# Moving the value differences and their hi/lo split from the attention phase into the convolution and gate phase, staged through a DRAM scratch

A Trainium2 kernel in Tile, reviewed for correctness before it was run.

## The reference

~~~python
import math
import jax, jax.numpy as jnp
from jax import lax
import numpy as np
D_MODEL = 1024
BATCH = 1
SEQ = 1024
DEPTH = 1
MEM_LEN = 256
RMS_EPS = 1e-6
SB_HEADS = 16
SB_HEAD_DIM = 64
SB_WIDTH = SB_HEADS * SB_HEAD_DIM
SB_BLOCK = 128
SSM_EXPAND = 2
SSM_INNER = SSM_EXPAND * D_MODEL
SSM_HEAD_DIM = 64
SSM_HEADS = SSM_INNER // SSM_HEAD_DIM
SSM_GROUPS = 4
SSM_STATE = 128
SSM_CONV = 4
SSM_CHUNK = 128
SSM_CONV_DIM = SSM_INNER + 2 * SSM_GROUPS * SSM_STATE
XA_HEADS = 4
XA_HEAD_DIM = D_MODEL // XA_HEADS
FFN_HIDDEN = ((8 * D_MODEL + 767) // 768) * 256
IN_SIZES = (SB_WIDTH, SB_WIDTH, SB_WIDTH, SSM_INNER, SSM_CONV_DIM, SSM_HEADS, D_MODEL, D_MODEL)
IN_WIDTH = 3 * SB_WIDTH + SSM_INNER + SSM_CONV_DIM + SSM_HEADS + 2 * D_MODEL
kernel_name = "hybrid_stickbreak_ssd_gated_block"
def _split(a, sizes):
    idx = tuple(int(i) for i in np.cumsum(sizes)[:-1])
    return jnp.split(a, idx, axis=-1)
def rms_norm(x, g):
    xf = x.astype(jnp.float32)
    y = xf * lax.rsqrt(jnp.mean(xf * xf, axis=-1, keepdims=True) + RMS_EPS)
    return (y * g.astype(jnp.float32)).astype(x.dtype)
def stick_breaking_attention(q, k, v):
    bsz, seq = q.shape[0], q.shape[1]
    qf = jnp.swapaxes(q.astype(jnp.float32), 1, 2) * (SB_HEAD_DIM ** -0.5)
    kf = jnp.swapaxes(k.astype(jnp.float32), 1, 2)
    vf = jnp.swapaxes(v.astype(jnp.float32), 1, 2)
    outs = []
    for blk in range(seq // SB_BLOCK):
        t0 = blk * SB_BLOCK
        t1 = t0 + SB_BLOCK
        z = jnp.einsum('bhtd,bhsd->bhts', qf[:, :, t0:t1], kf[:, :, :t1])
        causal = jnp.arange(t1)[None, :] < (t0 + jnp.arange(SB_BLOCK))[:, None]
        log_1mb = jnp.where(causal, jax.nn.log_sigmoid(-z), 0.0)
        tail = lax.cumsum(log_1mb, axis=3, reverse=True)
        w = jnp.where(causal, jnp.exp(z + tail), 0.0)
        outs.append(jnp.einsum('bhts,bhsd->bhtd', w, vf[:, :, :t1]))
    o = jnp.concatenate(outs, axis=2)
    return jnp.swapaxes(o, 1, 2).reshape(bsz, seq, SB_WIDTH)
def ssd_chunked(x, dt, a, bm, cm):
    b, l, h, p = x.shape
    g, n = bm.shape[2], bm.shape[3]
    e = h // g
    c = l // SSM_CHUNK
    xc = (x * dt[..., None]).reshape(b, c, SSM_CHUNK, g, e, p)
    a_dt = (dt * a).reshape(b, c, SSM_CHUNK, g, e).transpose(0, 1, 3, 4, 2)
    a_cs = jnp.cumsum(a_dt, axis=-1)
    bc = bm.reshape(b, c, SSM_CHUNK, g, n)
    cc = cm.reshape(b, c, SSM_CHUNK, g, n)
    tril = jnp.tril(jnp.ones((SSM_CHUNK, SSM_CHUNK), dtype=bool))
    decay = jnp.exp(jnp.where(tril, a_cs[..., :, None] - a_cs[..., None, :], -jnp.inf))
    cb = jnp.einsum('bclgn,bcsgn->bcgls', cc, bc)
    y_diag = jnp.einsum('bcgls,bcgels,bcsgep->bclgep', cb, decay, xc)
    decay_to_end = jnp.exp(a_cs[..., -1:] - a_cs)
    states = jnp.einsum('bclgn,bcgel,bclgep->bcgepn', bc, decay_to_end, xc)
    chunk_decay = jnp.exp(a_cs[..., -1])
    def step(prev, inp):
        st, dec = inp
        return prev * dec[..., None, None] + st, prev
    init = jnp.zeros((b, g, e, p, n), dtype=states.dtype)
    _, prev_states = lax.scan(step, init, (jnp.moveaxis(states, 1, 0), jnp.moveaxis(chunk_decay, 1, 0)))
    prev_states = jnp.moveaxis(prev_states, 0, 1)
    y_off = jnp.einsum('bclgn,bcgepn,bcgel->bclgep', cc, prev_states, jnp.exp(a_cs))
    return (y_diag + y_off).reshape(b, l, h, p)
def ssd_branch(z, xbc, dt_raw, conv_w, conv_b, dt_bias, a_log, d_skip, g_norm):
    bsz, seq = xbc.shape[0], xbc.shape[1]
    xbc = lax.conv_general_dilated(
        xbc, conv_w[:, None, :].astype(xbc.dtype), window_strides=(1,),
        padding=[(SSM_CONV - 1, 0)], dimension_numbers=('NWC', 'WIO', 'NWC'),
        feature_group_count=SSM_CONV_DIM)
    xbc = jax.nn.silu(xbc.astype(jnp.float32) + conv_b.astype(jnp.float32))
    xs, bm, cm = _split(xbc, (SSM_INNER, SSM_GROUPS * SSM_STATE, SSM_GROUPS * SSM_STATE))
    dt = jax.nn.softplus(dt_raw.astype(jnp.float32) + dt_bias.astype(jnp.float32))
    a = -jnp.exp(a_log.astype(jnp.float32))
    xh = xs.reshape(bsz, seq, SSM_HEADS, SSM_HEAD_DIM)
    y = ssd_chunked(xh, dt, a,
                    bm.reshape(bsz, seq, SSM_GROUPS, SSM_STATE),
                    cm.reshape(bsz, seq, SSM_GROUPS, SSM_STATE))
    y = y + d_skip.astype(jnp.float32)[:, None] * xh
    y = y.reshape(bsz, seq, SSM_INNER) * jax.nn.silu(z.astype(jnp.float32))
    yg = y.reshape(bsz, seq, SSM_GROUPS, SSM_INNER // SSM_GROUPS)
    yg = yg * lax.rsqrt(jnp.mean(yg * yg, axis=-1, keepdims=True) + RMS_EPS)
    return yg.reshape(bsz, seq, SSM_INNER) * g_norm.astype(jnp.float32)
def memory_cross_attention(h, mem_n, w_xq, w_xkv, w_xo):
    bsz, seq = h.shape[0], h.shape[1]
    q = (h @ w_xq).reshape(bsz, seq, XA_HEADS, XA_HEAD_DIM)
    k, v = _split(mem_n @ w_xkv, (D_MODEL, D_MODEL))
    k = k.reshape(bsz, MEM_LEN, XA_HEADS, XA_HEAD_DIM)
    v = v.reshape(bsz, MEM_LEN, XA_HEADS, XA_HEAD_DIM)
    s = jnp.einsum('bshd,bmhd->bhsm', q.astype(jnp.float32), k.astype(jnp.float32)) * (XA_HEAD_DIM ** -0.5)
    p = jax.nn.softmax(s, axis=-1)
    o = jnp.einsum('bhsm,bmhd->bshd', p, v.astype(jnp.float32)).reshape(bsz, seq, D_MODEL)
    return o.astype(h.dtype) @ w_xo
def swiglu(h, w_gu, w_down):
    gate, up = _split(h @ w_gu, (FFN_HIDDEN, FFN_HIDDEN))
    return (jax.nn.silu(gate) * up) @ w_down
def setup_inputs(seed: int = 0) -> dict:
    key = jax.random.key(seed)
    ks = jax.random.split(key, 32)
    f32 = jnp.float32
    def dense(k, shape, fan_in):
        return jax.random.normal(k, shape, f32) * (fan_in ** -0.5)
    def gain(k, shape):
        return 1.0 + 0.02 * jax.random.normal(k, shape, f32)
    dt0 = jnp.exp(jax.random.uniform(ks[5], (DEPTH, SSM_HEADS), f32,
                                     minval=math.log(1e-3), maxval=math.log(1e-1)))
    dt_bias = dt0 + jnp.log(-jnp.expm1(-dt0))
    a_log = jnp.log(jax.random.uniform(ks[6], (DEPTH, SSM_HEADS), f32, minval=1.0, maxval=16.0))
    return {
        "x": jax.random.normal(ks[0], (BATCH, SEQ, D_MODEL), f32),
        "mem": jax.random.normal(ks[1], (BATCH, MEM_LEN, D_MODEL), f32),
        "g_pre_mix": gain(ks[2], (DEPTH, D_MODEL)),
        "w_in": dense(ks[3], (DEPTH, D_MODEL, IN_WIDTH), D_MODEL),
        "conv_w": dense(ks[4], (DEPTH, SSM_CONV, SSM_CONV_DIM), SSM_CONV),
        "conv_b": 0.01 * jax.random.normal(ks[7], (DEPTH, SSM_CONV_DIM), f32),
        "dt_bias": dt_bias,
        "a_log": a_log,
        "d_skip": 1.0 + 0.1 * jax.random.normal(ks[8], (DEPTH, SSM_HEADS), f32),
        "g_ssm_norm": gain(ks[9], (DEPTH, SSM_INNER)),
        "w_br_att": dense(ks[10], (DEPTH, SB_WIDTH, D_MODEL), SB_WIDTH),
        "w_br_ssm": dense(ks[11], (DEPTH, SSM_INNER, D_MODEL), SSM_INNER),
        "w_mix_out": dense(ks[12], (DEPTH, D_MODEL, D_MODEL), D_MODEL),
        "g_post_mix": gain(ks[13], (DEPTH, D_MODEL)),
        "g_pre_xa": gain(ks[14], (DEPTH, D_MODEL)),
        "g_mem": gain(ks[15], (DEPTH, D_MODEL)),
        "w_xq": dense(ks[16], (DEPTH, D_MODEL, D_MODEL), D_MODEL),
        "w_xkv": dense(ks[17], (DEPTH, D_MODEL, 2 * D_MODEL), D_MODEL),
        "w_xo": dense(ks[18], (DEPTH, D_MODEL, D_MODEL), D_MODEL),
        "g_post_xa": gain(ks[19], (DEPTH, D_MODEL)),
        "g_pre_ffn": gain(ks[20], (DEPTH, D_MODEL)),
        "w_gu": dense(ks[21], (DEPTH, D_MODEL, 2 * FFN_HIDDEN), D_MODEL),
        "w_down": dense(ks[22], (DEPTH, FFN_HIDDEN, D_MODEL), FFN_HIDDEN),
        "g_post_ffn": gain(ks[23], (DEPTH, D_MODEL)),
    }
def reference(x, mem, g_pre_mix, w_in, conv_w, conv_b, dt_bias, a_log, d_skip, g_ssm_norm,
              w_br_att, w_br_ssm, w_mix_out, g_post_mix, g_pre_xa, g_mem, w_xq, w_xkv, w_xo,
              g_post_xa, g_pre_ffn, w_gu, w_down, g_post_ffn):
    bsz, seq = x.shape[0], x.shape[1]
    for l in range(DEPTH):
        h = rms_norm(x, g_pre_mix[l])
        q, k, v, z, xbc, dt_raw, ga, gs = _split(h @ w_in[l], IN_SIZES)
        o_att = stick_breaking_attention(
            q.reshape(bsz, seq, SB_HEADS, SB_HEAD_DIM),
            k.reshape(bsz, seq, SB_HEADS, SB_HEAD_DIM),
            v.reshape(bsz, seq, SB_HEADS, SB_HEAD_DIM)).astype(x.dtype)
        o_ssm = ssd_branch(z, xbc, dt_raw, conv_w[l], conv_b[l], dt_bias[l], a_log[l],
                           d_skip[l], g_ssm_norm[l]).astype(x.dtype)
        merged = jax.nn.sigmoid(ga) * (o_att @ w_br_att[l]) + jax.nn.sigmoid(gs) * (o_ssm @ w_br_ssm[l])
        x = x + rms_norm(merged @ w_mix_out[l], g_post_mix[l])
        h = rms_norm(x, g_pre_xa[l])
        mem_n = rms_norm(mem, g_mem[l])
        x = x + rms_norm(memory_cross_attention(h, mem_n, w_xq[l], w_xkv[l], w_xo[l]), g_post_xa[l])
        h = rms_norm(x, g_pre_ffn[l])
        x = x + rms_norm(swiglu(h, w_gu[l], w_down[l]), g_post_ffn[l])
    return x
_drawn_inputs = setup_inputs
def setup_inputs(seed=0):
    import zlib
    import numpy as np
    out = dict(_drawn_inputs(seed))
    spreads = {}
    factors = {'conv_b': 6.044,
     'g_ssm_norm': 4.316,
     'g_post_mix': 3.446,
     'g_pre_xa': 4.465,
     'g_mem': 3.002,
     'g_post_xa': 12.957,
     'g_pre_ffn': 11.753,
     'g_post_ffn': 23.603}
    for name, (base, spread) in spreads.items():
        noise = np.random.default_rng([zlib.crc32(name.encode()), seed]).standard_normal(out[name].shape)
        drawn = base * np.exp(spread * noise) if base else spread * noise
        out[name] = __import__('jax').numpy.asarray(drawn.astype(out[name].dtype))
    for name, factor in factors.items():
        out[name] = (out[name] * factor).astype(out[name].dtype)
    return out
~~~

## The kernel before

This version passed the check below.

Parts that the change does not touch are left out, as marked.

~~~python
from contextlib import ExitStack
import concourse.bass as bass
import concourse.tile as tile
from concourse import mybir
from concourse.masks import make_identity
from concourse._compat import with_exitstack
F32 = mybir.dt.float32
F32R = mybir.dt.float32r
BF16 = mybir.dt.bfloat16
AF = mybir.ActivationFunctionType
ALU = mybir.AluOpType
PSUM = bass.MemoryType.PSUM
DRAM = bass.MemoryType.DRAM
P = 128
S = 1024
D = 1024
KT = D // P
NCH = S // P
HALF = 512
EPS = 1e-6
C_Q, C_K, C_V, C_Z = 0, 1024, 2048, 3072
C_X, C_DT, C_GA = 5120, 8192, 8224
NH, HD = 16, 64
NG, GH = 4, 8
FFN = 2816
NF = FFN // P
ML = 256
FILL_LEFT, FILL_RIGHT = 96, 224
BIG, FAR = 3.0e38, -(2.0 ** 120)
@with_exitstack
def hybrid_block(ctx, tc, a, out, dbg=None):
    nc = tc.nc
    V, A, G, T = nc.vector, nc.scalar, nc.gpsimd, nc.tensor
    def pool(stack, name, bufs=1, space=None, side=None):
        kw = {} if space is None else {"space": space}
        if side is not None:
            kw["side"] = side
        if space is not DRAM:
            kw["reuse_waits"] = "tile"
        return stack.enter_context(tc.tile_pool(name=name, bufs=bufs, **kw))
    uid = [0]
    def mk(pl, shape, dt, tag, bufs=None):
        uid[0] += 1
        kw = {} if bufs is None else {"bufs": bufs}
        return pl.tile(shape, dt, tag=tag, name=f"{tag}_{uid[0]}", **kw)
    dram = pool(ctx, "scratch", 1, DRAM)
    def scr(name, shape, dt=F32):
        return dram.tile(shape, dt, tag=name, name=name)
    x_in, w_in = a["x"][0], a["w_in"][0]
    xs_d = [scr(f"xs_d{g}", [S, HALF]) for g in range(NG)]
    zs_d = scr("zs_d", [S, 2048])
    bf_d = scr("bf_d", [NG, P, S])
    cf_d = scr("cf_d", [NG, P, S])
    bt_d = [scr(f"bt_d{g}", [S, P]) for g in range(NG)]
    v_d = scr("v_d", [S + 1, D])
    g_d = scr("g_d", [2 * D, S])
    o_d = scr("o_d", [D, S])
    sum_d = scr("sum_d", [2, 32, S])
    key_d = scr("key_d", [2, 32, S])
    end_d = scr("end_d", [1, NCH, 32])
    dt_d = scr("dt_d", [32, S])
    hb_d = [scr(f"hb_d{i}", [P, 4, HALF]) for i in range(2)]
    kT_d = scr("kT_d", [P, KT, ML])
    vx_d = scr("vx_d", [ML, D])
    gu_d = scr("gu_d", [FFN, S])
    x2_d = scr("x2_d", [S, D])
    x3_d = scr("x3_d", [S, D])
    u_d = scr("u_d", [4, P, HALF])
    dts_d = scr("dts_d", [2, P, S // 4])
    turn = [0]
    def hi_sb(o, i, eng=None):
        if eng is None:
            turn[0] += 1
            eng = "pa"[turn[0] % 2]
        if eng == "p":
            G.tensor_scalar(o, i, 1.0, 0.0, ALU.mult, ALU.add)
        elif eng == "v":
            V.tensor_copy(o, i)
        else:
            A.activation(o, i, AF.Copy)
    def lo_of(o, i, hi, eng=V):
        eng.tensor_tensor(o, i, hi.bitcast(F32), ALU.subtract)
    def mm3(ps, sh, sl, mh, ml, start, stop):
        first = T.matmul(ps, sh, mh, start=start, stop=False)
        T.matmul(ps, sh, ml, start=False, stop=False)
        T.matmul(ps, sl, mh, start=False, stop=stop)
        return first
    def load_split(wp, src, shape, rb=3, eng=None):
        raw = mk(wp, shape, F32, "wraw", bufs=rb)
        nc.sync.dma_start(raw, src)
        hi = mk(wp, shape, F32R, "whi")
        lo = mk(wp, shape, F32R, "wlo")
        hi_sb(hi, raw, eng)
        lo_of(lo, raw, hi)
        return hi, lo
    def colblock(w, c0, n=P):
        return w[:, c0:c0 + n].rearrange("(k p) f -> p k f", p=P)
    cp = pool(ctx, "const")
# ... lines 99 to 102 left out
    def columns(pp, tag, sp, stag):
# ... lines 104 to 107 left out
        for nm, n in (("conv_b", 24), ("g_ssm_norm", 16)):
            nc.sync.dma_start(prm[1][rows[nm]:rows[nm] + n, :], a[nm][0].rearrange("(f p) -> f p", p=P))
        for i, t in enumerate(prm):
            ps = mk(pp, [P, 4, P], F32, tag)[:, 0]
            T.transpose(ps, t, ident)
# ... lines 113 to 136 left out
    def pre_norm(psp, xt, yt, gbc, outs):
        ms = mk(stats, [P, 1], F32, "ms")
        A.activation(yt, xt, AF.Square, scale=D ** -0.5, accum_out=ms)
        V.scalar_tensor_tensor(yt, xt, rstd_of(ms), gbc, ALU.mult, ALU.mult)
        for kh, (hi, lo) in enumerate(outs):
            pt = mk(psp, [P, 4, P], F32, "tr")
            for k in range(4):
# ... lines 144 to 150 left out
    def winograd_weights(rawp, sfp, swp, loads, pool_ops=0):
# ... lines 152 to 163 left out
        both = {}
        for i in ((6, 0, 1, 2, 3, 4, 5) if pool_ops else range(7)):
            both[i] = mk(swp, [P, 2, 4, P], F32R, "sw")
        for i, t in enumerate((a11, s1, s2, a12, s3, s4, a22)):
            w = both[i][:, 0], both[i][:, 1]
            on_pool = i < pool_ops
            hi_sb(w[0], t, "p" if on_pool else "a")
            lo_of(w[1], t, w[0], G if on_pool else V)
            ws.append(w)
        return ws
    def issue_behind(ins, mark):
        tc.add_manual_dep(ins.ins, mark.ins.name,
# ... lines 176 to 181 left out
    def winograd_pair(psp, ws, hb, y):
# ... lines 183 to 196 left out
        V.tensor_tensor(y[0][1], y[0][1], pc_, ALU.add)
        acc3(pa_, wa22, hb["t4"], False, True)
        return pa_
    HB = ("b11", "b21", "b22", "t1")
    HT = ("t2", "t3", "t4")
    LATE_GATES = 4
    with ExitStack() as pa:
# ... lines 204 to 223 left out
        def product(ps, ts, nm, first, last):
            bh, bl = hb[nm]
            def step(k):
                def run():
                    wp = wps[k % len(wps)]
                    wh, wl = mk(wp, [P, HALF], F32R, "zh"), mk(wp, [P, HALF], F32R, "zl")
                    raw = ts[k // 2][:, k % 2, :]
                    hi_sb(wh, raw, "a")
                    lo_of(wl, raw, wh)
                    for c in range(4):
                        cs = slice(c * P, (c + 1) * P)
# ... lines 235 to 247 left out
        with ExitStack() as p1:
# ... lines 249 to 267 left out
            wdh, wdl = [mk(mp, [P, KT, 32], F32R, n) for n in ("wdh", "wdl")]
            hi_sb(wdh, wd, "p")
            lo_of(wdl, wd, wdh, G)
            def normed(c):
                xt = xts[c]
# ... lines 273 to 286 left out
            def dt_raw(c, q):
                du = mk(mt4, [32, P], F32, "du")
                pdt = mk(psp, [P, HALF], F32, "pdt", bufs=1)
                for k in range(KT):
                    hi, lo = q[k // 4]
# ... lines 292 to 294 left out
            def first_half(c):
                q = []
                for kh, nm in enumerate(("b11", "b21")):
                    q.append(put(nm, c, turned(xts[c], kh)))
                return lambda: dt_raw(c, q)
            def second_half(c):
# ... lines 301 to 307 left out
                q12 = [mk(bt, [P, 4, P], F32R, n) for n in ("b12h", "b12l")]
                hi_sb(q12[0], t3, "a")
                lo_of(q12[1], t3, q12[0], G)
                for i in range(2):
                    nc.sync.dma_start(hb_d[i][:, :, cs], q12[i].bitcast(F32))
# ... lines 313 to 319 left out
                put("t3", c, t3, G)
                put("t4", c, t4_, G)
                return lambda: dt_raw(c + 4, (q12, q22))
            def v_out(c, i, x, to):
                A.activation(to, x, AF.Copy)
                nc.sync.dma_start(v_d[1 + c * P:1 + (c + 1) * P, i * HALF:(i + 1) * HALF], to)
            def z_out(c, i, x, to):
                A.activation(to, x, AF.Sigmoid)
# ... lines 328 to 372 left out
            normed(4)
            for i, s in enumerate(steps_v + steps_z):
                if i == 4:
                    load_z()
# ... lines 377 to 386 left out
        with ExitStack() as p1:
# ... lines 388 to 394 left out
            for i in range(2):
                nc.sync.dma_start(v_d[0:1, i * HALF:(i + 1) * HALF], zrow[0:1])
            def put_z(c, i, x):
                if c % 2 == 0:
# ... lines 399 to 403 left out
            def put_v(c, i, x):
                vt = mk(op, [P, S], F32, "zo")[:, 0:HALF]
                A.activation(vt, x, AF.Copy)
                nc.sync.dma_start(v_d[1 + c * P:1 + (c + 1) * P, i * HALF:(i + 1) * HALF], vt)
            def dt_chain():
                QT = S // 4
# ... lines 410 to 446 left out
                V.tensor_tensor_scan(acs, keep, adt, 0.0, ALU.mult, ALU.add)
                for j, t in enumerate((dtf, acs)):
                    nc.sync.dma_start(dts_d[j], t)
                V.tensor_scalar(key, dtf, 1e-37, None, ALU.max)
# ... lines 451 to 453 left out
                for (src, dst), (hi, lo) in zip(((acs, sum_d), (key, key_d)), ((u, e), (rc, q_))):
                    hi, lo = hi.bitcast(F32R), lo.bitcast(F32R)
                    V.tensor_copy(hi, src)
                    lo_of(lo, src, hi)
                    for j, t in enumerate((hi, lo)):
                        for q in range(4):
                            nc.sync.dma_start(dst[j, :, q * QT:(q + 1) * QT], t[q * 32:(q + 1) * 32].bitcast(F32))
                yield
            def token_major(j, c0, put, i0, early=False, beside=()):
                beside = iter(beside)
                bb = ((psa, "ma"), (psb, "mb"))[::1 if j % 2 == 0 else -1]
                def bank(x):
                    pl, tag = bb[x]
# ... lines 467 to 474 left out
                if not early:
                    b11_, b21_, b22_, b12_ = block(rv, 0, c0), block(rp, 0, c0 + HALF), block(rp, 512, c0 + HALF), block(rv, 512, c0)
                    pa_ = bank(0)
                    times(pa_, b11_, "b11", True, False)
                else:
                    b21_, b22_, b11_, b12_ = block(rp, 0, c0 + HALF), block(rp, 512, c0 + HALF), block(rv, 0, c0), block(rv, 512, c0)
                    u = us[j]
                    if u is None:
                        u = [mk(zu, [P, HALF], F32, "zu") for _ in range(4)]
                        for c in range(4):
                            nc.sync.dma_start(u[c], u_d[c])
                s1 = [mk(rp, [P, 2, HALF], F32, "zr") for _ in range(2)]
                E_ = V if j == 0 else G
# ... lines 488 to 514 left out
                for c in range(4):
                    V.tensor_tensor(w[c], w[c], pa_[c], ALU.add)
                    put(c + 4, i0 + 1, w[c])
                times(pa_, b22_, "t4", False, True)
                for c in range(4):
                    x = mk(kp, [P, HALF], F32, "zk")
# ... lines 521 to 530 left out
        dtp = pool(ph, "dtp", side="right")
        dtm = mk(dtp, [P, NCH, 32], F32, "dtm")
        acm = mk(dtp, [P, NCH, 32], F32, "acm")
        eam = mk(dtp, [P, NCH, 32], F32, "eam")
        wm = mk(dtp, [P, NCH, 32], F32, "wm")
        cdm = mk(dtp, [P, NCH, 32], F32, "cdm")
        with ExitStack() as p1:
            rp = pool(p1, "xraw", 3, side="right")
            sfp = pool(p1, "xsf", 3, side="right"), pool(p1, "xsf4", 1, side="right")
            swp = pool(p1, "xsw", 9)
            t4 = pool(p1, "t4b", 6)
            t2 = pool(p1, "t2c", 2)
            dts = mk(pool(p1, "dts"), [P, 2, S // 4], F32, "dts")
            psp = pool(p1, "psx0", 6, PSUM)
            ps1 = pool(p1, "ps1b", 2, PSUM)
            def adjacent(c0):
                def loads(r, kh):
                    yield r.rearrange("p k b f -> p k (b f)"), w_in[kh * 512:(kh + 1) * 512, c0:c0 + 2 * P].rearrange("(k p) f -> p k f", p=P)
                return loads
            pend = []
            def tail(f, acc):
                dst = xs_d[f // 4][:, (f % 4) * P:(f % 4 + 1) * P] if f < 16 else bt_d[f - 16]
                for half in range(2):
                    pt = mk(ps1, [P, HALF], F32, "tr")
                    for c in range(4):
                        cc = half * 4 + c
                        T.transpose(pt[:, c * P:(c + 1) * P], acc[:, cc * P:(cc + 1) * P], ident)
                    st = mk(t2, [P, HALF], F32, "b2")
                    A.activation(st, pt, AF.Copy)
                    nc.sync.dma_start(dst[half * HALF:(half + 1) * HALF].rearrange("(c p) f -> p c f", p=P),
                                      st.rearrange("p (c f) -> p c f", f=P))
            def conv(f, y):
                acc = mk(t4, [P, S], F32, "b4")
                A.activation(acc, y, AF.Identity, scale=cw(3, f), bias=pcol("conv_b", f))
                for sh in (1, 2, 3):
                    V.scalar_tensor_tensor(acc[:, sh:], y[:, :S - sh], cw(3 - sh, f), acc[:, sh:], ALU.mult, ALU.add)
                A.activation(y, acc, AF.Sigmoid)
                V.tensor_tensor(acc, acc, y, ALU.mult)
                if 16 <= f < 20:
                    nc.sync.dma_start(bf_d[f - 16], acc)
                if f >= 20:
                    nc.sync.dma_start(cf_d[f - 20], acc)
                else:
                    pend.append((f, acc))
            def gate(f, y):
                A.activation(y, y, AF.Sigmoid)
                nc.sync.dma_start(g_d[f * P:(f + 1) * P, :], y)
            def pair(c0, f, fin, npool):
                ws = winograd_weights(rp, sfp, swp, adjacent(c0), npool)
                y = [mk(t4, [P, S], F32, "b4") for _ in range(2)]
                ys = [[t[:, 0:HALF], t[:, HALF:S]] for t in y]
                p = winograd_pair(psp, ws, hb, ys)
                while pend:
                    tail(*pend.pop(0))
                A.activation(ys[1][0], p, AF.Copy)
                fin(f, y[0])
                fin(f + 1, y[1])
            jobs = [(C_X + f * P, f, conv) for f in list(range(16, 24, 2)) + list(range(0, 16, 2))]
            gts = [(C_GA + f * P, f, gate) for f in range(0, 16 - LATE_GATES, 2)]
            order = [(-(-(i + 0.5) / len(l)), n, j) for n, l in enumerate((jobs, gts)) for i, j in enumerate(l)]
            order = [t[2] for t in sorted(order, key=lambda t: t[:2])]
            order.remove(gts[-1])
            order.append(gts[-1])
            def dt_columns():
                for i, dst in enumerate((dtm, acm)):
                    src = dts[:, i]
                    ps = mk(ps1, [P, HALF], F32, "tr")
                    for j in range(2):
                        T.transpose(ps[:, j * P:(j + 1) * P], src[:, j * P:(j + 1) * P], ident)
                        V.tensor_copy(dst.rearrange("p (q j) h -> p j q h", j=2)[:, j],
                                      ps[:, j * P:(j + 1) * P].rearrange("p (q h) -> p q h", h=32))
                nc.sync.dma_start(end_d, acm[P - 1:P])
                nc.sync.dma_start(cdm, end_d[0].partition_broadcast(P))
                A.activation(eam, acm, AF.Exp)
                V.tensor_tensor(wm, cdm, acm, ALU.subtract)
                A.activation(wm, wm, AF.Exp)
                V.tensor_tensor(wm, wm, dtm, ALU.mult)
                A.activation(cdm, cdm, AF.Exp)
            for j in range(2):
                nc.sync.dma_start(dts[:, j], dts_d[j])
            for i, j in enumerate(order):
                if i == 8:
                    dt_columns()
                pair(*j, 3 if i == 0 else 0)
            while pend:
                tail(*pend.pop(0))
            b12 = tuple(mk(hp_, [P, 4, HALF], F32R, "t1" + s) for s in "hl")
            for i in range(2):
                nc.sync.dma_start(b12[i].bitcast(F32), hb_d[i])
            quarters = [[hb["b11"], b12], [hb["b21"], hb["b22"]]]
            def hT(k, half):
                return tuple(t[:, k % 4, :] for t in quarters[k // 4][half])
        pa2.close()
        with ExitStack() as p2:
            wp = pool(p2, "w2", 2, side="right")
            vp = pool(p2, "vp", 2, side="right")
            t2 = pool(p2, "t2b", 2, side="right")
            cb_ = pool(p2, "cst2", 1, side="right")
            bp = pool(p2, "beta", 4, side="right")
            wt = pool(p2, "wt", 4, side="right")
            qk = pool(p2, "qk", 4, side="right")
            psm = pool(p2, "psm", 2, PSUM)
            psc = pool(p2, "psc", 3, PSUM)
            pst = pool(p2, "pst", 2, PSUM)
            psv = pool(p2, "psv", 1, PSUM)
            mask = mk(cb_, [P, S], BF16, "mask")
            V.memset(mask, 0.0)
            G.affine_select(mask[:, S - P:], mask[:, S - P:], [[-1, P]], ALU.is_gt, 1.0, base=0, channel_multiplier=1)
            marks = []
            PIN = 8
            FQ = 1
            def dense(c0, evac):
                st = {}
                def first():
                    st["w"] = load_split(wp, colblock(w_in, c0), [P, KT, P], 1)
                def part(half, kk):
                    def run():
                        if kk == 0:
                            st["ps"] = mk(psm, [P, HALF], F32, "mm")
                        whi, wlo = st["w"]
                        for k in range(kk * FQ, kk * FQ + FQ):
                            ins = mm3(st["ps"], whi[:, k, :], wlo[:, k, :], *hT(k, half), k == 0, k == KT - 1)
                            if k == kk * FQ and len(marks) >= PIN:
                                issue_behind(ins, marks[-PIN])
                        if kk == KT // FQ - 1:
                            evac(st["ps"], half)
                    return run
                return [first] + [part(half, kk) for half in range(2) for kk in range(KT // FQ)]
            heads = {}
            def qk_proj(hp):
                for j in range(2):
                    heads[2 * hp + j] = {}
                def ev_q(ps, half):
                    sl = slice(half * HALF, (half + 1) * HALF)
                    for j in range(2):
                        hd = heads[2 * hp + j]
                        if half == 0:
                            hd["q"] = mk(qk, [P, S], F32R, "qs")
                        pj = ps[j * HD:(j + 1) * HD]
                        q = hd["q"]
                        A.activation(q[0:HD, sl], pj, AF.Copy)
                        V.tensor_tensor(q[HD:P, sl], pj, q[0:HD, sl].bitcast(F32), ALU.subtract)
                def ev_k(ps, half):
                    sl = slice(half * HALF, (half + 1) * HALF)
                    for j in range(2):
                        hd = heads[2 * hp + j]
                        if half == 0:
                            hd["kh"] = mk(qk, [P, S], F32R, "kh")
                            hd["kl"] = mk(qk, [P, S], F32R, "kl")
                        pj = ps[j * HD:(j + 1) * HD]
                        kh, kl = hd["kh"], hd["kl"]
                        A.activation(kh[0:HD, sl], pj, AF.Copy)
                        V.tensor_tensor(kl[0:HD, sl], pj, kh[0:HD, sl].bitcast(F32), ALU.subtract)
                        nc.sync.dma_start(kh[HD:P, sl].bitcast(F32), kh[0:HD, sl].bitcast(F32))
                        nc.sync.dma_start(kl[HD:P, sl].bitcast(F32), kl[0:HD, sl].bitcast(F32))
                return dense(C_Q + hp * P, ev_q), dense(C_K + hp * P, ev_k)
            def gate_proj(gi):
                def ev(ps, half):
                    gt = mk(t2, [P, HALF], F32, "gt")
                    A.activation(gt, ps, AF.Sigmoid)
                    nc.sync.dma_start(g_d[gi * P:(gi + 1) * P, half * HALF:(half + 1) * HALF], gt)
                return dense(C_GA + gi * P, ev)
            dvs = {}
            def differences(h):
                j = h % 2
                if j == 0:
                    va, vb = [mk(vp, [P, NCH, P], F32, n, bufs=1) for n in ("va", "vb")]
                    for t, r in ((va, 0), (vb, 1)):
                        nc.sync.dma_start(t, v_d[r:S + r, h * HD:(h + 2) * HD].rearrange("(c p) d -> p c d", p=P))
                    G.tensor_tensor(va, va, vb, ALU.subtract)
                    dvs[0] = va
                dv = dvs[0][:, :, j * HD:(j + 1) * HD]
                vt = mk(vp, [P, NCH, P], F32R, "v")
                hi_sb(vt[:, :, 0:HD], dv, "p")
                lo_of(vt[:, :, HD:P], dv, vt[:, :, 0:HD], G)
                heads[h]["v"] = vt
            def scores(h, half, tb, ns_):
                def run():
                    hd = heads[h]
                    if half == 0 and tb == 0:
                        differences(h)
                    b = half * 4 + tb
                    L = (b + 1) * P
                    nt = mk(bp, [P, (half + 1) * HALF], F32, f"n{half}")
                    ns_.append(nt)
                    for s0 in range(0, L, HALF):
                        s1 = min(L, s0 + HALF)
                        ps = mk(psc, [P, HALF], F32, "sc")[:, :s1 - s0]
                        T.matmul(ps, hd["q"][:, b * P:(b + 1) * P], hd["kh"][:, s0:s1], start=True, stop=False)
                        marks.append(T.matmul(ps, hd["q"][:, b * P:(b + 1) * P], hd["kl"][:, s0:s1], start=False, stop=True))
                        A.activation(nt[:, s0:s1], ps, AF.Sigmoid, scale=-(HD ** -0.5))
                    V.tensor_tensor_scan(nt[:, 0:L][:, ::-1], nt[:, 0:L][:, ::-1], mask[:, S - L:][:, ::-1], 1.0, ALU.mult, ALU.max)
                return run
            ots = {}
            LAG = 3
            def values(h, half, ns_):
                st = {}
                ni = 4 * (half + 1)
                def tr(i):
                    t0 = max(0, i - 4 * half)
                    pt = mk(pst, [P, HALF], F32, "tr")
                    for tb in range(t0, 4):
                        T.transpose(pt[:, tb * P:(tb + 1) * P], ns_[tb][:, i * P:(i + 1) * P], ident)
                    wh = mk(wt, [P, HALF], F32R, "wth")
                    wl = mk(wt, [P, HALF], F32R, "wtl")
                    A.activation(wh[:, t0 * P:], pt[:, t0 * P:], AF.Identity, bias=mone)
                    V.scalar_tensor_tensor(wl[:, t0 * P:], pt[:, t0 * P:], -1.0, wh[:, t0 * P:].bitcast(F32), ALU.add, ALU.subtract)
                    st[i] = (wh, wl, t0 * P)
                def av(i):
                    if i == 0:
                        st["po"] = mk(psv, [P, HALF], F32, "av")
                    po, vt = st["po"], heads[h]["v"]
                    wh, wl, off = st[i]
                    T.matmul(po[:, off:], vt[:, i, :], wh[:, off:], start=i == 0, stop=False)
                    marks.append(T.matmul(po[:, off:], vt[:, i, :], wl[:, off:], start=False, stop=i == ni - 1))
                    if i == ni - 1:
                        hp, j = h // 2, h % 2
                        if (hp, half) not in ots:
                            ots[hp, half] = mk(t2, [P, HALF], F32, "oT")
                        o = ots[hp, half]
                        tmp = mk(t2, [P, HALF], F32, "gt")[0:HD]
                        A.activation(tmp, po[HD:P], AF.Copy)
                        V.tensor_tensor(o[j * HD:(j + 1) * HD], po[0:HD], tmp, ALU.add)
                        if j == 1:
                            nc.sync.dma_start(o_d[hp * P:(hp + 1) * P, half * HALF:(half + 1) * HALF], o)
                def step(i):
                    def run():
# ... lines 758 to 763 left out
            def interleave(*lists):
                items = []
                for n, (l, a0, a1) in enumerate(lists):
                    for i, f in enumerate(l):
                        items.append((a0 + (a1 - a0) * (i + 0.5) / len(l), n, f))
                for _, _, f in sorted(items, key=lambda t: t[:2]):
                    f()
            def qk_quanta(hp):
                if hp >= NH // 2:
                    return [[]] * 4
                q, k = qk_proj(hp)
                n = KT // FQ + 1
                return [q[:n], q[n:] + k[:1], k[1:n], k[n:]]
# ... lines 777 to 779 left out
            NM = 2 * NH
# ... lines 781 to 784 left out
            for m in range(NM):
                h, half = m // 2, m % 2
                hp, r = m // 4, m % 4
                s1 = [scores((m + 1) // 2, (m + 1) % 2, tb, ns_[m + 1]) for tb in range(4)] if m + 1 < NM else []
                if r == 3:
                    nxt = qk_quanta(hp + 2)
                dn = nxt[(r + 1) % 4]
                if m >= NM - 5:
# ... lines 793 to 798 left out
    with ExitStack() as p3:
        AHEAD = 2
        gb = pool(p3, "gbs", 2)
        sm = pool(p3, "smp", 2)
        t4 = pool(p3, "s4p", 3)
        t2 = pool(p3, "s2p", 9)
        ep = pool(p3, "exps", 1)
# ... lines 806 to 808 left out
        ps = pool(p3, "ps3", 1, PSUM)
        def bc(t, c, g, n=HD):
            return t[:, c, g * GH:(g + 1) * GH].unsqueeze(2).to_broadcast([P, GH, n])
        def v3(t, n=HD):
            return t.rearrange("p (h d) -> p h d", d=n)
        grp = {}
        chk = {}
        four = {}
        NROW = 2
        HEADS, ONES = (0, 32), 64
# ... lines 819 to 832 left out
        def open_four(g, q):
# ... lines 834 to 836 left out
            for j in range(2):
                nc.sync.dma_start(d["keys"][HEADS[j]:HEADS[j] + GH].bitcast(F32), key_d[j, g * GH:(g + 1) * GH, cols])
            bfm = d["bfm"] = mk(sm, [P, HALF], F32, "bfm", bufs=1)
            nc.sync.dma_start(bfm, bf_d[g][:, cols])
            cfm = d["cfm"] = mk(sm, [P, HALF], F32, "cfm", bufs=1)
            nc.sync.dma_start(cfm, cf_d[g][:, cols])
            btm = mk(sm, [P, 4, P], F32, "btm", bufs=1)
            nc.sync.dma_start(btm, bt_d[g][cols, :].rearrange("(c p) n -> p c n", p=P))
            bh = d["bh"] = mk(sm, [P, 4, P], F32R, "bh")
            bl = d["bl"] = mk(sm, [P, 4, P], F32R, "bl")
            hi_sb(bh, btm, "a")
            lo_of(bl, btm, bh)
            ch = d["ch"] = mk(sm, [P, HALF], F32R, "ch")
            cl = d["cl"] = mk(sm, [P, HALF], F32R, "cl")
            hi_sb(ch, cfm, "a")
            lo_of(cl, cfm, ch)
            pm = mk(ps, [P, 4, P], F32, "dec", bufs=2)
            for ci in range(4):
                cs = slice(ci * P, (ci + 1) * P)
# ... lines 856 to 859 left out
        def prep(n):
            g, c = divmod(n, NCH)
            q, ci = divmod(c, 4)
            if c == 0:
# ... lines 864 to 874 left out
            nc.sync.dma_start(xs, xs_d[g][rows_, :])
            seg = d["seg"] = mk(t4, [P, GH, P], F32, "s4")
            for j in range(2):
                hs = slice(4 * j, 4 * j + 4)
                pe = mk(ps, [P, 4, P], F32, "dec", bufs=2)
                T.matmul(pe, f4["keys"][:, cs], cr[:, hs, :], start=True, stop=True)
                A.activation(seg[:, hs, :], pe, AF.Exp)
            V.scalar_tensor_tensor(seg, seg, BIG, f4["cb"][:, ci, :].unsqueeze(1).to_broadcast([P, GH, P]), ALU.min, ALU.mult)
            d["ch"], d["cl"] = f4["ch"][:, cs], f4["cl"][:, cs]
            if c < NCH - 1:
                d["bh"], d["bl"] = f4["bh"][:, ci, :], f4["bl"][:, ci, :]
                xw = mk(t2, [P, HALF], F32, "s2")
                G.tensor_tensor(v3(xw), v3(xs), bc(wm, c, g), ALU.mult)
                xwh = d["xwh"] = mk(t2, [P, HALF], F32R, "s2r", bufs=4)
                xwl = d["xwl"] = mk(t2, [P, HALF], F32R, "s2r", bufs=4)
                hi_sb(xwh, xw, "a")
                lo_of(xwl, xw, xwh)
        def states(n):
            g, c = divmod(n, NCH)
            d, gd = chk[n], grp[g]
            if c == NCH - 1:
                return
            pst_ = mk(ps, [P, HALF], F32, "pst")
            marks.append(mm3(pst_, d["bh"], d["bl"], d["xwh"], d["xwl"], True, True))
            state = mk(gb, [P, HALF], F32, "state")
            if c == 0:
                A.activation(state, pst_, AF.Copy)
            else:
                G.tensor_tensor(v3(state), v3(gd["state"]), bc(cdm, c, g), ALU.mult)
                V.tensor_tensor(state, state, pst_, ALU.add)
            gd["state"] = state
            sth = mk(gb, [P, HALF], F32R, "sth")
            stl = mk(gb, [P, HALF], F32R, "stl")
            hi_sb(sth, state, "a")
            lo_of(stl, state, sth)
            gd["st", c + 1] = (sth, stl)
        def outp(n):
            g, c = divmod(n, NCH)
            d, gd = chk[n], grp[g]
            rows_ = slice(c * P, (c + 1) * P)
# ... lines 915 to 917 left out
            y = mk(t2, [P, HALF], F32, "s2")
            G.tensor_tensor(v3(y), v3(xs), dsk[:, g * GH:(g + 1) * GH].unsqueeze(2).to_broadcast([P, GH, HD]), ALU.mult)
            if c > 0:
                po = mk(ps, [P, HALF], F32, "po")
# ... lines 922 to 926 left out
            for h in range(GH - 1, -1, -1):
                hs = slice(max(0, h * HD - 32), (h + 1) * HD)
                ins = T.matmul(pd[:, hs], seg[:, h, :], xs[:, hs], start=True, stop=True)
                if h == GH - 1:
                    marks.append(ins)
            V.tensor_tensor(y, y, pd, ALU.add)
            V.tensor_tensor(y, y, zs, ALU.mult)
            junk = mk(t2, [P, HALF], BF16, "junk", bufs=1)
            ms = mk(stats, [P, 1], F32, "ms")
            A.activation(junk, y, AF.Square, scale=float(HALF) ** -0.5, accum_out=ms)
            A.activation(y, y, AF.Copy, scale=rstd_of(ms))
            d["y"] = y
        def flip(n):
            g, c = divmod(n, NCH)
            half, ci = divmod(c, 4)
            gd = grp[g]
# ... lines 943 to 968 left out
        def branch(g, half, f):
# ... lines 970 to 972 left out
            fs = slice(f % 4 * P, (f % 4 + 1) * P)
            pb = mk(ps, [P, HALF], F32, "mm", bufs=2)
            for k in range(4):
                mm3(pb, w[:, k, 0, fs], w[:, k, 1, fs], oh[:, k, :], ol[:, k, :], k == 0, k == 3)
            if g == 0:
                A.activation(acc[f][:, sl], pb, AF.Copy)
            else:
                V.tensor_tensor(acc[f][:, sl], acc[f][:, sl], pb, ALU.add)
        mh = mk(ot, [P, KT, ML], F32R, "oth")
# ... lines 982 to 986 left out
        def memory(m):
# ... lines 988 to 992 left out
            for kh in range(2):
                pt = mk(ps, [P, 4, P], F32, "mm", bufs=2)
                for k in range(4):
                    T.transpose(pt[:, k, :], xt[:, (kh * 4 + k) * P:(kh * 4 + k + 1) * P], ident)
# ... lines 997 to 999 left out
        def mem_quanta():
            st = {"n": 0}
            def two_loads(src, k):
# ... lines 1003 to 1008 left out
                hi, lo = [st["room"][:, (2 * i + j) * D:(2 * i + j + 1) * D] for j in range(2)]
                hi_sb(hi, raw, "a")
                lo_of(lo, raw, hi)
                return [x.rearrange("p (k f) -> p k f", k=k) for x in (hi, lo)]
            def kload(f):
# ... lines 1014 to 1016 left out
            def kpart(f, q):
                def run():
                    if q == 0:
                        st["p"] = mk(ps, [P, HALF], F32, "mm", bufs=2)
                    for k in range(2 * q, 2 * q + 2):
                        whi, wlo = st["w", f]
# ... lines 1023 to 1035 left out
            def vpart(n, kk, m):
                def run():
                    if kk == 0:
                        st["pv", m] = mk(ps, [P, HALF], F32, "mm", bufs=2)
                    for r in range(2):
                        k = 2 * kk + r
# ... lines 1042 to 1054 left out
            yield loads[1]
            for i, ps_ in enumerate(parts):
                if i + 2 < len(loads):
                    yield loads[i + 2]
# ... lines 1059 to 1064 left out
        NQ = len(mq)
# ... lines 1066 to 1068 left out
        MEM_SPAN = 8
        NN = NG * NCH
        loads = {}
        for g in range(NG):
            for i, (fh, kk) in enumerate(((0, 0), (0, 1), (1, 0), (1, 1))):
                loads.setdefault(g * NCH + AHEAD + 3 + i, []).append((g, fh, kk))
        todo = []
        for n in range(-AHEAD, NN + 4):
            if AHEAD <= n + AHEAD < NN:
                prep(n + AHEAD)
            mem_work((n + AHEAD) * NQ / MEM_SPAN)
            for l in loads.pop(n, []):
                branch_load(*l)
            if todo and todo[0][0] <= n:
                todo.pop(0)[1]()
            if 0 <= n + 1 < NN:
                states(n + 1)
# ... lines 1086 to 1088 left out
            mem_work((n + AHEAD + 0.67) * NQ / MEM_SPAN)
            if todo and todo[0][0] <= n:
                todo.pop(0)[1]()
            if 0 <= n - 2 < NN:
# ... lines 1093 to 1154 left out
    AFTER_M, AFTER_O = 5, 5
    marks = []
    def out_proj(half, act, w, t4, psp, x_src, x_dst, gpost, gpre, nxt):
        wh, wl = w
        for ci in range(4):
# ... lines 1160 to 1317 left out
    NSTD = 2
    q6 = ExitStack()
    fdp = pool(q6, "fd0", 1, side="right")
    with ExitStack() as q4:
# ... lines 1322 to 1326 left out
        psp = pool(q4, "psf", 8, PSUM)
        def gated(f, half, gate, up):
            sg = mk(t2, [P, HALF], F32, "t2")
            A.activation(sg, gate, AF.Sigmoid)
# ... lines 1331 to 1395 left out
    with q6, ExitStack() as q5:
        NB, NO, NS = 4, 6, 5
# ... lines 1398 to 1426 left out
        def group(fs, first, last=False):
# ... lines 1428 to 1445 left out
            E_ = V if first else G
# ... lines 1447 to 1590 left out
_INS = ["x", "mem", "g_pre_mix", "w_in", "conv_w", "conv_b", "dt_bias", "a_log", "d_skip", "g_ssm_norm",
        "w_br_att", "w_br_ssm", "w_mix_out", "g_post_mix", "g_pre_xa", "g_mem", "w_xq", "w_xkv", "w_xo",
        "g_post_xa", "g_pre_ffn", "w_gu", "w_down", "g_post_ffn"]
def kernel(**inputs):
# ... lines 1595 to 1601 left out
    for name in _INS:
        v = _np.ascontiguousarray(inputs[name])
        arrays[f"in_{name}_dram"] = v
        args[name] = nc.dram_tensor(f"in_{name}_dram", v.shape, _mybir.dt.from_np(v.dtype), kind="ExternalInput").ap()
    out = nc.dram_tensor("out_0_dram", (1, S, D), F32, kind="ExternalOutput").ap()
# ... lines 1607 to 1611 left out
~~~

## The change

The attention phase formed `v[t-1] - v[t]` and its float32r hi/lo split per head on GpSimd, next to the score and value matmuls. The change does that work earlier, one head pair at a time, after the gate pairs of the convolution phase, using ACT and VectorE and the idle `b4` slots. The split halves go to a DRAM scratch `dv_d`. The attention phase then fetches each head's `[P, NCH, P]` operand with one DMA and drops the `va` and `vb` staging tiles.

~~~diff
--- before.py
+++ after.py
@@ -52,8 +52,9 @@
     bf_d = scr("bf_d", [NG, P, S])
     cf_d = scr("cf_d", [NG, P, S])
     bt_d = [scr(f"bt_d{g}", [S, P]) for g in range(NG)]
     v_d = scr("v_d", [S + 1, D])
+    dv_d = scr("dv_d", [S, NH * P])
     g_d = scr("g_d", [2 * D, S])
     o_d = scr("o_d", [D, S])
     sum_d = scr("sum_d", [2, 32, S])
     key_d = scr("key_d", [2, 32, S])
@@ -574,8 +575,21 @@
                     pend.append((f, acc))
             def gate(f, y):
                 A.activation(y, y, AF.Sigmoid)
                 nc.sync.dma_start(g_d[f * P:(f + 1) * P, :], y)
+            def differences(hp):
+                va, vb, o = [mk(t4, [P, S], F32, "b4") for _ in range(3)]
+                for t, r in ((va, 0), (vb, 1)):
+                    nc.sync.dma_start(t.rearrange("p (c d) -> p c d", d=P),
+                                      v_d[r:S + r, hp * P:(hp + 1) * P].rearrange("(c p) d -> p c d", p=P))
+                V.tensor_tensor(va, va, vb, ALU.subtract)
+                for j, t in enumerate((vb, o)):
+                    dv = va.rearrange("p (c d) -> p c d", d=P)[:, :, j * HD:(j + 1) * HD]
+                    vt = t.bitcast(F32R).rearrange("p (c d) -> p c d", d=P)
+                    hi_sb(vt[:, :, 0:HD], dv, "a")
+                    lo_of(vt[:, :, HD:P], dv, vt[:, :, 0:HD])
+                    h = 2 * hp + j
+                    nc.sync.dma_start(dv_d[:, h * P:(h + 1) * P].rearrange("(c p) d -> p c d", p=P), vt.bitcast(F32))
             def pair(c0, f, fin, npool):
                 ws = winograd_weights(rp, sfp, swp, adjacent(c0), npool)
                 y = [mk(t4, [P, S], F32, "b4") for _ in range(2)]
                 ys = [[t[:, 0:HALF], t[:, HALF:S]] for t in y]
@@ -607,12 +621,18 @@
                 V.tensor_tensor(wm, wm, dtm, ALU.mult)
                 A.activation(cdm, cdm, AF.Exp)
             for j in range(2):
                 nc.sync.dma_start(dts[:, j], dts_d[j])
+            todo = NH // 2
             for i, j in enumerate(order):
                 if i == 8:
                     dt_columns()
                 pair(*j, 3 if i == 0 else 0)
+                if j[2] is gate:
+                    for hp in range(2 if todo > 6 else 1):
+                        if todo:
+                            differences(NH // 2 - todo)
+                            todo -= 1
             while pend:
                 tail(*pend.pop(0))
             b12 = tuple(mk(hp_, [P, 4, HALF], F32R, "t1" + s) for s in "hl")
             for i in range(2):
@@ -689,27 +709,16 @@
                     gt = mk(t2, [P, HALF], F32, "gt")
                     A.activation(gt, ps, AF.Sigmoid)
                     nc.sync.dma_start(g_d[gi * P:(gi + 1) * P, half * HALF:(half + 1) * HALF], gt)
                 return dense(C_GA + gi * P, ev)
-            dvs = {}
-            def differences(h):
-                j = h % 2
-                if j == 0:
-                    va, vb = [mk(vp, [P, NCH, P], F32, n, bufs=1) for n in ("va", "vb")]
-                    for t, r in ((va, 0), (vb, 1)):
-                        nc.sync.dma_start(t, v_d[r:S + r, h * HD:(h + 2) * HD].rearrange("(c p) d -> p c d", p=P))
-                    G.tensor_tensor(va, va, vb, ALU.subtract)
-                    dvs[0] = va
-                dv = dvs[0][:, :, j * HD:(j + 1) * HD]
-                vt = mk(vp, [P, NCH, P], F32R, "v")
-                hi_sb(vt[:, :, 0:HD], dv, "p")
-                lo_of(vt[:, :, HD:P], dv, vt[:, :, 0:HD], G)
-                heads[h]["v"] = vt
+            def values_of(h):
+                vt = heads[h]["v"] = mk(vp, [P, NCH, P], F32R, "v")
+                nc.sync.dma_start(vt.bitcast(F32), dv_d[:, h * P:(h + 1) * P].rearrange("(c p) d -> p c d", p=P))
             def scores(h, half, tb, ns_):
                 def run():
                     hd = heads[h]
                     if half == 0 and tb == 0:
-                        differences(h)
+                        values_of(h)
                     b = half * 4 + tb
                     L = (b + 1) * P
                     nt = mk(bp, [P, (half + 1) * HALF], F32, f"n{half}")
                     ns_.append(nt)
~~~

## The check

The check is the build for the chip, then a run in the instruction-level simulator with its race detector on. The run must end, and the outputs must be finite and agree with the reference within bounds. The ways it can end:

A. it passes
B. a data race: two accesses to the same memory (SBUF, PSUM or DRAM) that nothing orders, a PSUM bank conflict among them
C. a semaphore race: a wait that different increments can meet, or an increment or clear that is not ordered with a wait and can change what the wait sees
D. deadlock or hang: instructions wait on each other for ever, whether the build finds the cycle, the simulator stops, or the run times out
E. NaN or inf turns up in an output or on the way
F. wrong values: finite, but they differ from the reference by more than the check allows
G. a read of memory that was never written or still holds another tile's data, or an access out of bounds
H. the build refuses the kernel: no space, an operand or instruction that the hardware rules do not allow, or a check of the builder such as low-precision accumulation
I. the chip stops the program with an error

## The review, before the run

**Coverage of `dv_d`: who writes it, trip by trip.** This is the riskiest place. `dv_d` is `[S, NH * P]`, so 2048 columns. `differences(hp)` writes columns `2*hp*P` to `(2*hp+2)*P`, so full coverage needs calls for hp = 0..7.

The only call site is inside `for i, j in enumerate(order)`, under `if j[2] is gate:`. The number of gate entries comes from `gts = [... for f in range(0, 16 - LATE_GATES, 2)]` with `LATE_GATES = 4`. That is f = 0, 2, 4, 6, 8, 10: six entries. `order.remove(gts[-1])` and `order.append(gts[-1])` move one entry and keep the count.

The counter starts at `todo = NH // 2` = 8. Each gate runs `range(2 if todo > 6 else 1)`, whose bound is evaluated once on entry:

- gate 1: todo 8, two calls (hp 0, 1), leaving 6
- gate 2: `6 > 6` is false, one call (hp 2), leaving 5
- gate 3: hp 3, leaving 4
- gate 4: hp 4, leaving 3
- gate 5: hp 5, leaving 2
- gate 6: hp 6, leaving 1

That makes seven calls. hp = 7 is never produced, and nothing drains `todo` after the loop; only `while pend: tail(...)` follows. Seven gate pairs would have sufficed, but the last four gate blocks are left to the attention phase.

**Readers of `dv_d`.** `scores(h, 0, 0)` calls `values_of(h)` for every head from 0 to 15. For h = 14 and 15 the DMA reads `dv_d[:, 1792:2048]`, which nothing in the kernel wrote. The old GpSimd path that computed these heads has been deleted, so there is no fallback.

The unwritten DRAM holds NaN in the simulator. It would reach `vt`, the `av` matmuls, `o_d` rows 896..1023, and through the attention projection every output row. If the read itself is not reported, NaN is what appears next.

**Ordering through `dv_d` and `v_d` for the written heads.** Both are Tile DRAM tiles, so store-to-load dependences are tracked. `v_d`, row 0 included, is written in the earlier `p1` blocks. Safe.

**Slots of `b4` (6).** A gate pair drains `pend` before `fin`, and `gate` adds nothing to it. At `differences` no `acc` is therefore held for a later tail. Two calls take 3 + 3 slots, and earlier `y` tiles free when their stores finish. A following pair needs two `y` and two `acc`. No cycle found.

**In-place reuse of `vb`.** `vb` is read by `V.tensor_tensor(va, va, vb, ALU.subtract)`, then overwritten by `hi_sb(vt[:, :, 0:HD], dv, "a")`. This is a tracked write-after-read on one tile. `lo_of` reads `va` and the hi half and writes the disjoint columns 64..127. Safe.

**Slots of `v` (2).** The rotation is as before: head h+2 waits for head h's last `av`. Only the writer changed, from GpSimd to DMA.

**Shapes.** `[P, S]` viewed as `p (c d)` with d = 128 is `[128, 8, 128]`. It matches the `(c p) d -> p c d` view of a `[1024, 128]` block on both the store and the load. Hi in 0:64 and lo in 64:128 match the old `vt`. In bounds: 16 * 128 = 2048.

**Dtypes.** The Trainium skill, "DMA: Bandwidth & Descriptors", says a float32r destination always casts and that casting needs the GpSimd path. Both ends here are viewed as F32 by `vt.bitcast(F32)`, so the sync queue is legal. `b12` already loads this way.

**Numerics.** Same subtraction order and same split, with ACT rounding in place of GpSimd, as elsewhere in the kernel. Safe.

**PSUM and space.** The change adds no PSUM use. SBUF use falls by `va` and `vb`.

**Least trust:** the `todo` loop, which supplies seven head pairs where eight are read.

A 3%, B 1%, C 1%, D 2%, E 31%, F 2%, G 58%, H 1%, I 1%

Forecast: G.

## The result

The version produced NaN or inf.

~~~text
NonfiniteError: dv_d_69 has 131072 nan elements, 100%
~~~

## The repair

A later version passed the same check. Against the failing version:

~~~diff
--- before.py
+++ after.py
@@ -571,40 +571,44 @@
                     nc.sync.dma_start(bf_d[f - 16], acc)
                 if f >= 20:
                     nc.sync.dma_start(cf_d[f - 20], acc)
                 else:
                     pend.append((f, acc))
             def gate(f, y):
                 A.activation(y, y, AF.Sigmoid)
                 nc.sync.dma_start(g_d[f * P:(f + 1) * P, :], y)
             def differences(hp):
-                va, vb, o = [mk(t4, [P, S], F32, "b4") for _ in range(3)]
+                va, vb = [mk(t4, [P, S], F32, "b4") for _ in range(2)]
                 for t, r in ((va, 0), (vb, 1)):
                     nc.sync.dma_start(t.rearrange("p (c d) -> p c d", d=P),
                                       v_d[r:S + r, hp * P:(hp + 1) * P].rearrange("(c p) d -> p c d", p=P))
-                V.tensor_tensor(va, va, vb, ALU.subtract)
-                for j, t in enumerate((vb, o)):
-                    dv = va.rearrange("p (c d) -> p c d", d=P)[:, :, j * HD:(j + 1) * HD]
-                    vt = t.bitcast(F32R).rearrange("p (c d) -> p c d", d=P)
-                    hi_sb(vt[:, :, 0:HD], dv, "a")
-                    lo_of(vt[:, :, HD:P], dv, vt[:, :, 0:HD])
-                    h = 2 * hp + j
-                    nc.sync.dma_start(dv_d[:, h * P:(h + 1) * P].rearrange("(c p) d -> p c d", p=P), vt.bitcast(F32))
-            def pair(c0, f, fin, npool):
+                def split():
+                    V.tensor_tensor(va, va, vb, ALU.subtract)
+                    dv = va.rearrange("p (c d) -> p c d", d=P)
+                    for j, t in enumerate((vb, va)):
+                        vt = t.bitcast(F32R).rearrange("p (c d) -> p c d", d=P)
+                        hi_sb(vt[:, :, 0:HD], dv[:, :, j * HD:(j + 1) * HD], "a")
+                        lo_of(vt[:, :, HD:P], dv[:, :, j * HD:(j + 1) * HD], vt[:, :, 0:HD])
+                        h = 2 * hp + j
+                        nc.sync.dma_start(dv_d[:, h * P:(h + 1) * P].rearrange("(c p) d -> p c d", p=P), vt.bitcast(F32))
+                return split
+            def pair(c0, f, fin, npool, beside=()):
                 ws = winograd_weights(rp, sfp, swp, adjacent(c0), npool)
                 y = [mk(t4, [P, S], F32, "b4") for _ in range(2)]
                 ys = [[t[:, 0:HALF], t[:, HALF:S]] for t in y]
                 p = winograd_pair(psp, ws, hb, ys)
                 while pend:
                     tail(*pend.pop(0))
                 A.activation(ys[1][0], p, AF.Copy)
                 fin(f, y[0])
                 fin(f + 1, y[1])
+                for h in beside:
+                    differences(h)()
             jobs = [(C_X + f * P, f, conv) for f in list(range(16, 24, 2)) + list(range(0, 16, 2))]
             gts = [(C_GA + f * P, f, gate) for f in range(0, 16 - LATE_GATES, 2)]
             order = [(-(-(i + 0.5) / len(l)), n, j) for n, l in enumerate((jobs, gts)) for i, j in enumerate(l)]
             order = [t[2] for t in sorted(order, key=lambda t: t[:2])]
             order.remove(gts[-1])
             order.append(gts[-1])
             def dt_columns():
                 for i, dst in enumerate((dtm, acm)):
                     src = dts[:, i]
@@ -620,24 +624,21 @@
                 A.activation(wm, wm, AF.Exp)
                 V.tensor_tensor(wm, wm, dtm, ALU.mult)
                 A.activation(cdm, cdm, AF.Exp)
             for j in range(2):
                 nc.sync.dma_start(dts[:, j], dts_d[j])
             todo = NH // 2
             for i, j in enumerate(order):
                 if i == 8:
                     dt_columns()
-                pair(*j, 3 if i == 0 else 0)
-                if j[2] is gate:
-                    for hp in range(2 if todo > 6 else 1):
-                        if todo:
-                            differences(NH // 2 - todo)
-                            todo -= 1
+                n = 0 if j[2] is not gate else 2 if todo > 5 else 1
+                pair(*j, 3 if i == 0 else 0, range(NH // 2 - todo, NH // 2 - todo + n))
+                todo -= n
             while pend:
                 tail(*pend.pop(0))
             b12 = tuple(mk(hp_, [P, 4, HALF], F32R, "t1" + s) for s in "hl")
             for i in range(2):
                 nc.sync.dma_start(b12[i].bitcast(F32), hb_d[i])
             quarters = [[hb["b11"], b12], [hb["b21"], hb["b22"]]]
             def hT(k, half):
                 return tuple(t[:, k % 4, :] for t in quarters[k // 4][half])
         pa2.close()
~~~

## Which parts matter

Each of these was run through the same check:

- only the part of the repair at lines 584 to 592 (from `V.tensor_tensor(va, va, vb, ALU.subtract)`) of the failing version: produced NaN or inf, as before
- the repair without its part at lines 580 to 580 (from `va, vb, o = [mk(t4, [P, S], F32, "b4") for _ in range(3)]`) of the failing version: passed the check
- the repair without its part at lines 602 to 602 (from `jobs = [(C_X + f * P, f, conv) for f in list(range(16, 24, 2)) + list(`) of the failing version: produced NaN or inf, as before
- the repair without its part at lines 629 to 634 (from `pair(*j, 3 if i == 0 else 0)`) of the failing version: produced NaN or inf, as before

## Why

The count of calls to `differences` falls one short of the head pairs that the attention phase reads.

`gts` is built from `range(0, 16 - LATE_GATES, 2)` with `LATE_GATES = 4`, so f takes 0, 2, 4, 6, 8, 10 and there are six gate pairs. The `remove` and `append` on `order` keep that number. In the failing version each gate pair runs `for hp in range(2 if todo > 6 else 1):`, with `todo = NH // 2` = 8 at the start. Gate pair 1 makes two calls and leaves 6. At gate pair 2 the test `6 > 6` is false, so each of gate pairs 2 to 6 makes one call. That is 2 + 5 = 7 calls, for hp 0 to 6, and `todo` ends at 1. Nothing after the loop spends the remainder.

The stores therefore cover heads 0 to 13, columns 0 to 1791 of `dv_d`. `values_of(h)` is called for all sixteen heads, so heads 14 and 15 load columns 1792 to 2047, which nothing wrote. The simulator fills unwritten memory with NaN.

The message fits: one head's load is `[S, P]`, and 1024 * 128 = 131072 elements, all NaN. In code order head 14's load is the first to touch such columns. The message does not name the head.

The cure is the new arithmetic, `n = 0 if j[2] is not gate else 2 if todo > 5 else 1`. Gate pair 1 takes 8 to 6. Gate pair 2 takes 6 to 4, because `6 > 5` holds. Gate pairs 3 to 6 take one each, down to 0. All eight pairs are written, so the hole is filled and the check is not merely silenced.

The rest of the repair moves the call into `pair` through `beside`, and writes it as `differences(h)()` because `differences` now returns a `split` closure that must be called. The three failing part runs have to be read with that in mind.

- With only lines 584 to 592, the old loop calls `differences` and drops the closure, so no split stores to `dv_d` at all.
- Without the part at 629 to 634, the same happens: the old loop drops the closure.
- Without the part at 602, `pair` accepts `beside` and never walks it, so again nothing is stored.

These runs show that `dv_d` must be filled by calls that actually execute. None of them tests the threshold alone.

The part at line 580 has nothing to do with the fault: the repair passes with `va, vb, o` kept. The in-place reuse of `va` for the second head saves a tile and does not bear on coverage. Moving the call inside `pair` is likewise not needed by the count.

The smallest repair that the arithmetic supports is to change `todo > 6` to `todo > 5` in the failing version, or to drain `todo` after the loop. Neither was run. The evidence also does not settle whether the failing version had a second defect behind this one, though nothing shown points to one.

## On a chip

Yes, it would do harm: the attention for heads 14 and 15 would use whatever bytes lay in those `dv_d` columns, giving wrong output that could be finite, and nothing in the kernel would report it. This rests on the code, where no store covers those columns; what the memory would hold on a chip is shown nowhere.

## The review in hindsight

The review named the cause exactly and chose another letter: it forecast G, and the result was E. The deciding step was counting the gate pairs and the value of `todo` after each: "That makes seven calls. hp = 7 is never produced, and nothing drains `todo` after the loop". The count of six gates and the columns `dv_d[:, 1792:2048]` were both right.

The sentence "If the read itself is not reported, NaN is what appears next." held. The flaw is in the odds: the 58% on G assumed that reading unwritten DRAM would be reported as such. The review had already stated that unwritten DRAM holds NaN in the simulator. No earlier tile was involved here: `dv_d` is a DRAM scratch, and nothing had written those columns. The NaN fill was then the thing to be seen, and it was caught at the load of `dv_d` itself, before the matmuls the review traced.

## What to carry to other kernels

When work is moved from its consumer to a producer phase and hung on another loop's trips, count the calls with real numbers and compare them with what the consumer reads; a budget counter must end at zero, or be drained after the loop. Test a threshold at its exact boundary, as with `6 > 6` here. In this simulator a scratch region that nothing wrote showed up as NaN at its load, and the element count in the message gave the size of one load, a single head's block and half of what was missing. When a helper is changed to return a closure, check that every caller invokes it, or the stores vanish altogether.
